# A change to a kernel

A Trainium2 kernel in raw Bass. Each change is traced through the code before it is run; then its result is given, and at the end why.

## The inputs

From the reference program:

~~~python
D_MODEL = 1024
BATCH = 1
SEQ = 256
DEPTH = 2
N_MIXERS = 2
N_POOL_LAYERS = (DEPTH + 1) // 2
N_ATTN_LAYERS = DEPTH // 2
POOL_WINDOWS = (2, 4, 8, 16)
POOL_GROUPS = len(POOL_WINDOWS)
POOL_CH = D_MODEL // POOL_GROUPS
ATTN_PATTERNS = ((128, 1), (512, 4), (2048, 16))
N_ATTN_GROUPS = len(ATTN_PATTERNS)
HEAD_DIM = 64
N_HEADS = D_MODEL // HEAD_DIM
Q_BLOCK = 128
N_EXPERTS = 64
TOP_K = 8
N_EXPERT_GROUPS = 8
TOPK_GROUPS = 4
D_EXPERT = 256
D_SHARED = 256
ROUTED_SCALE = 2.5
EXPERT_ROWS = 256
ALPHA = (2 * DEPTH) ** 0.25
BETA = (8 * DEPTH) ** -0.25
LN_EPS = 1e-5
kernel_name = "hybrid_pool_dilated_attn_moe_deepnorm"
F32 = jnp.float32
_drawn_inputs = setup_inputs
def setup_inputs(seed: int = 0) -> dict:
    key = jax.random.key(seed)
    ks = jax.random.split(key, 22)
    D = D_MODEL
    def nrm(k, shape, std):
        return jax.random.normal(k, shape, F32) * std
    return {
        "x": nrm(ks[0], (BATCH, SEQ, D), 1.0),
        "c": nrm(ks[1], (BATCH, D), 1.0),
        "ada_w": nrm(ks[2], (DEPTH, D, 6 * D), 0.2 * D ** -0.5),
        "ada_b": nrm(ks[3], (DEPTH, 6 * D), 0.02),
        "pool_w_in": nrm(ks[4], (N_POOL_LAYERS, D, D), D ** -0.5),
        "pool_w_grp": nrm(ks[5], (N_POOL_LAYERS, POOL_GROUPS, POOL_CH, POOL_CH), POOL_CH ** -0.5),
        "pool_scale": 1.0 + nrm(ks[6], (N_POOL_LAYERS, D), 0.1),
        "pool_w_out": nrm(ks[7], (N_POOL_LAYERS, D, D), BETA * D ** -0.5),
        "attn_w_in": nrm(ks[8], (N_ATTN_LAYERS, D, N_ATTN_GROUPS * 3 * D), D ** -0.5),
        "attn_w_out": nrm(ks[9], (N_ATTN_LAYERS, D, D), BETA * D ** -0.5),
        "ln1_g": 1.0 + nrm(ks[10], (DEPTH, D), 0.05),
        "ln1_b": nrm(ks[11], (DEPTH, D), 0.02),
        "router_w": nrm(ks[12], (DEPTH, D, N_EXPERTS), D ** -0.5),
        "router_b": nrm(ks[13], (DEPTH, N_EXPERTS), 0.01),
        "exp_w_gu": nrm(ks[14], (DEPTH, N_EXPERTS, D, 2 * D_EXPERT), D ** -0.5),
        "exp_w_down": nrm(ks[15], (DEPTH, N_EXPERTS, D_EXPERT, D), BETA * D_EXPERT ** -0.5),
        "sh_w_gu": nrm(ks[16], (DEPTH, D, 2 * D_SHARED), D ** -0.5),
        "sh_w_down": nrm(ks[17], (DEPTH, D_SHARED, D), BETA * D_SHARED ** -0.5),
        "ln2_g": 1.0 + nrm(ks[18], (DEPTH, D), 0.05),
        "ln2_b": nrm(ks[19], (DEPTH, D), 0.02),
    }
def setup_inputs(seed=0):
    import zlib
    import numpy as np
    out = dict(_drawn_inputs(seed))
    spreads = {}
    factors = {}
    for name, (base, spread) in spreads.items():
        noise = np.random.default_rng([zlib.crc32(name.encode()), seed]).standard_normal(out[name].shape)
        drawn = base * np.exp(spread * noise) if base else spread * noise
        out[name] = __import__('jax').numpy.asarray(drawn.astype(out[name].dtype))
    for name, factor in factors.items():
        out[name] = (out[name] * factor).astype(out[name].dtype)
    return out
~~~

## The kernel

This version passes the check below. Parts that the changes do not touch are left out, as marked.

~~~python
import math
from contextlib import ExitStack
import numpy as np
import concourse.bass as bass
from concourse import mybir
F32 = mybir.dt.float32
F32R = mybir.dt.float32r
BF16 = mybir.dt.bfloat16
I32 = mybir.dt.int32
ALU = mybir.AluOpType
ACT = mybir.ActivationFunctionType
AX = mybir.AxisListType
P = 128
D = 1024
KD = D // P
T = 256
TT = T // P
LAYERS = 2
MODS = 6
# ... lines 20 to 22 left out
NG = 3
DILATIONS = (1, 4, 16)
STEPS = (128, 128, 128)
HD = 64
HEADS = 16
HB = 4
BATCHES = HEADS // HB
BCOL = HB * HD
# ... lines 31 to 37 left out
SLOTS = 64
QUAD = 4
NQ = E // QUAD
OCT = 2 * QUAD
# ... lines 42 to 45 left out
HALF = 512
UNIT = 2048
UNITS = 12
# ... lines 49 to 52 left out
COL_COND, COL_POOL, COL_BIAS, COL_NORM = 0, 8, 16, 80
COL_WORDS = 128
ADA_SLICES = 2 * MODS * LAYERS
# ... lines 56 to 89 left out
        self.engine, self.sem, self.n = engine, sem, 0
# ... lines 91 to 96 left out
def build(nc, a, out):
    ctx = ExitStack()
    with ctx:
        def sb(name, shape, dt=F32):
            return ctx.enter_context(nc.sbuf_tensor(name, shape, dt))
        def sem(name):
            return ctx.enter_context(nc.semaphore(name))
# ... lines 104 to 115 left out
        cols = sb("columns", [P, COL_WORDS])
        scale = sb("h_scale", [P, 4, KD])
# ... lines 118 to 142 left out
        most = sb("most_tokens", [P, 1])
# ... lines 144 to 149 left out
        PS = ctx.enter_context(nc.psum_tensor("psum", [P, 8, HALF], F32))
# ... lines 151 to 153 left out
        def phase(name, byte, shape, dt=F32):
            return nc.alloc_sbuf_tensor_at(name, shape, dt, offset=arena + 4 * UNITS * UNIT + byte)
        def in_route(name, n, shape, dt=F32):
            return nc.alloc_sbuf_tensor_at(name, shape, dt, offset=at_route + 4 * TT * E * n)
        selm = in_route("selection_masked", 0, [P, TT, E])
        lgT = in_route("logits_T", 0, [P, T])
# ... lines 160 to 164 left out
        def in_weights(name, unit, shape, dt=F32, byte=0):
            return nc.alloc_sbuf_tensor_at(name, shape, dt, offset=arena + 4 * UNIT * unit + byte)
        XgT = [slots0, phase("slots_of_tokens1", 0, [P, KD, OCT * SLOTS])]
        at_hT = arena + 4 * (UNITS * UNIT + 12288 + TT * D + 2 * D + KD * OCT * SLOTS)
        tmp = phase("residual_or_h", 0, [P, TT, D])
        hsh = phase("shared_hidden", 8192, [P, TT, HID])
        HTs = phase("shared_hidden_T", 10240, [P, KH, T])
# ... lines 172 to 178 left out
        PT = phase("slots_T", 44032, [P, T], F32R)
        Pm = [phase("slot_matrix0", 45056, [P, TT, OCT * SLOTS], F32R),
              nc.alloc_sbuf_tensor_at("slot_matrix1", [P, TT, OCT * SLOTS], F32R, offset=at_hT + 4096)]
        zT = phase("window_means_T", 0, [P, KD, T])
        u = phase("pool_in", 16384, [P, TT, D])
        y1T = phase("pool_mixed_T", 24576, [P, KD, T])
        more_sums = phase("more_modulation_sums", 8192, [P, 2, HALF])
        w_grp = phase("pool_group_weights", 32768, [P, 4, 2, 2 * P])
        bands = phase("pool_bands", 40960, [P, TT, 4, T])
        ada_late = phase("modulation_weights", 32768, [P, KD, HALF])
        qkv = phase("qkv", 0, [P, 2, NG, 3, HALF])
# ... lines 190 to 197 stand in the diff
            return W[:, u0 * UNIT:(u0 + n) * UNIT]
        ada_slice = [(0, s) for s in (SC1, SH1)] * 2 + [(0, G1)] * 2 + [(0, s) for s in (SC2, SH2)] * 2 + [(0, G2)] * 2
        ada_slice += [(1, s) for s in (SC1, SH1)] * 2 + [(1, G1)] * 2 + [(1, s) for s in (SC2, SH2)] * 2 + [(1, G2)] * 2
        ada_place = [0, 2, 4, 6, "S", 0, 2, 4, 6, "S", "X", "S", 0, 2, 4, 6] + ["S"] * 8
        def ada_half(n):
            return n % 2 if ada_slice[n][1] in (G1, G2) else n % 4 // 2
        def ada_w(n):
            at = ada_place[n]
            if at == "S":
                return slots0
            if at == "X":
                return ada_late
            return units(at, 2).rearrange("p (k n) -> p k n", k=KD)
# ... lines 211 to 217 stand in the diff
            return acc[:, n % 2, :] if n >= 16 or n % 4 < 2 else more_sums[:, n % 4 - 2, :]
        def sums_free(n):
            return max(16, n - 1) if n >= 16 else max(0, n - 3)
        def stage_of(n):
            L, kind = ada_slice[n]
            return 2 * L + (kind in (SC2, SH2))
        w_in = [units(8 + 2 * i, 2).rearrange("p (k n) -> p k n", k=KD // 2) for i in range(2)]
        w_out = units(8, 4).rearrange("p (k n) -> p k n", k=KD)
        def gu_w(s):
            return units(3 * s, 2).rearrange("p (k n) -> p k n", k=KD)
# ... lines 228 to 237 stand in the diff
        ada_mm, ada_copied, ada_acc = sem("ada_mm"), sem("ada_copied"), sem("ada_accumulated")
        sum_mm, sum_read, gate_in = sem("ada_sum_mm"), sem("ada_sum_read"), [sem(f"gate_bias_in{i}") for i in range(2)]
        dve_steps, pool_steps = sem("dve_steps"), sem("pool_steps")
        h_ready, h_act = sem("h_chunk_ready"), sem("h_chunk_ready_act")
# ... lines 242 to 248 left out
        y_ready = sem("mixer_or_experts_ready")
        y_read = sem("y_read")
# ... lines 251 to 255 left out
        logits_mm, sig_ready, mask_ready, rank_mm, sel_used = (sem(n) for n in ("logits_mm", "sig_ready", "mask_ready", "rank_mm", "sel_used"))
        waves_ready = sem("waves_ready")
        sh_gu, sh_silu, sh_h, sh_T, sh_HT, sh_dn = (sem(n) for n in ("sh_gu", "sh_silu", "sh_h", "sh_T", "sh_HT", "sh_dn"))
        shw_in = sem("shared_in")
        raw_in = [sem(f"slice_in{n}") for n in range(RAW)]
        w_hi, w_lo = sem("slice_high"), sem("slice_low")
        dist_in = sem("dist_in")
        proj_mm, proj_copied = sem("proj_mm"), sem("proj_copied")
        s_mm, s_biased, max_ready, p_exp, t_mm = sem("s_mm"), sem("s_biased"), sem("max_ready"), sem("p_exp"), sem("p_T_mm")
        z_ready, p_ready = sem("softmax_inverse_ready"), sem("probabilities_ready")
        pT_act, pT_dve, o_mm, o_ready = sem("pT_act"), sem("pT_dve"), sem("o_mm"), sem("o_ready")
        out_done = sem("out_done")
        class Loop:
            def __init__(self, L):
                self.gu_in = [sem(f"gu_in{L}_{s}") for s in range(QUAD)]
# ... lines 271 to 292 left out
        def proj_of_head(h):
            hb, hh = h // HB, h % HB
            if hb >= BATCHES - 2:
                before, after = ([0, 1], [2]) if hh == 0 else ([3, 4], [5]) if hh == 1 else ([6, 7], [8])
                if h >= HEADS - HB - 1:
                    return [], []
            else:
                before, after = [([0], [1]), ([2], [3]), ([4], [5]), ([6, 7], [8])][hh]
            return [9 * (hb + 1) + j for j in before], [9 * (hb + 1) + j for j in after]
        def scores_late(h):
            return h % HB == HB - 1 and h // HB < BATCHES - 2
        def out_of_head(h):
            return {HEADS - 5: (0, 1), HEADS - 4: (2, 3), HEADS - 3: (4, 5), HEADS - 2: (6,)}.get(h, ())
        def place(h):
            return h // HB, h % HB // 2, h % 2
# ... lines 308 to 314 stand in the diff
            return ((0, 2), (2, 4), (0, 2), (0, 2))[m][t]
        def hT_chunk(m, t, k):
            return PS[:, hT_bank(m, t) + k // 4, k % 4 * P:(k % 4 + 1) * P]
# ... lines 318 to 325 left out
        def o_in(v, h):
            hb, pair, it = place(h)
            return in_order(v, 2 * hb + pair)[:, 2 * it:2 * it + 2]
# ... lines 329 to 334 left out
        def gain(engine, ops, step, n, tiles=range(TT)):
# ... lines 336 to 341 left out
            for t in tiles:
                engine.wait_ge(norm_ready, TT * n + t + 1)
                step(ops.tensor_tensor(x[:, t], x[:, t], lnp[:, 0], ALU.mult))
                step.settle()
                ops.tensor_tensor(x[:, t], x[:, t], lnp[:, 1], ALU.add).then_inc(x_ready[t], 1)
# ... lines 347 to 353 stand in the diff
                L, s = ada_slice[n]
                sp.dma_start(ada_w(n)[:, :, :] if ada_place[n] in ("S", "X") else ada_w(n), a["ada_w"][L, SOURCE[s], ada_half(n)]).then_inc(loaded(n)[0], 16)
            sp.dma_start(cols[:, :], a["cols"]).then_inc(cols_in, 16)
# ... lines 357 to 360 left out
            sp.dma_start(units(8, 2), a["pool_w_in"][0]).then_inc(win_in[0], 16)
            load_ada(2)
            load_ada(3)
            sp.dma_start(units(10, 2), a["pool_w_in"][1]).then_inc(win_in[1], 16)
# ... lines 365 to 367 left out
            sp.wait_ge(ada_mm, 1)
            load_ada(5)
            sp.wait_ge(ada_mm, 2)
            load_ada(6)
            sp.wait_ge(first_u, 1)
            sp.dma_start(units(8, 2), a["pool_w_out"][0]).then_inc(wout_in[0], 16)
            sp.wait_ge(ada_mm, 3)
            load_ada(7)
            sp.wait_ge(u_mm, 4)
            sp.dma_start(units(10, 2), a["pool_w_out"][1]).then_inc(wout_in[1], 16)
            sp.wait_ge(ada_mm, 4)
# ... lines 379 to 386 left out
            def experts(L):
# ... lines 388 to 394 left out
                for e in range(3):
                    if L == 0:
                        sp.wait_ge(ada_acc, (3, 4, 5)[e])
                        if e == 2:
                            sp.wait_ge(ada_acc, 6)
                            load_ada(11)
                            sp.wait_ge(y_ready, 2 * TT)
# ... lines 402 to 422 left out
                nw = sp.value_load(waves[0:1, 0:1], min_val=1, max_val=T // SLOTS)
# ... lines 424 to 428 left out
            nw = experts(0)
            def load_slice(n):
                if n < 9 * BATCHES:
# ... lines 432 to 438 stand in the diff
            halves_before = sp.value_load(waves[0:1, 2:3], min_val=E - 2, max_val=T // SLOTS * E - 2)
            halves = sp.snap(nw * E)
            sp.wait_ge(loops[0].gu_mm, before_last)
# ... lines 442 to 445 left out
            sp.wait_ge(loops[0].gu_mm, pairs)
            load_slice(0)
            load_ada(15)
# ... lines 449 to 457 stand in the diff
                if n in GEMV_LOADS:
                    m = 17 + GEMV_LOADS.index(n)
                    sp.wait_ge(ada_acc, m - 10)
                    load_ada(m)
                sp.wait_ge(w_lo, n - RAW + 1)
                load_slice(n)
            sp.wait_ge(w_lo, SLICES)
            sp.wait_ge(o_ready, HEADS)
            shared(1)
            sp.wait_ge(y_ready, 6 * TT)
# ... lines 468 to 473 left out
        def _(pool):
# ... lines 475 to 487 left out
            pool.wait_ge(ada_mm, 3)
# ... lines 489 to 493 left out
            def lower_h(L):
                pool.wait_ge(y_ready, 2 * TT * (2 * L + 1))
                for t in range(TT):
                    pool.wait_ge(hi_ready, TT * L + t + 1)
                    G.tensor_tensor(hfs[:, 1, t], x[:, t].rearrange("p (q k) -> p k q", k=KD), hfs[:, 0, t].bitcast(F32), ALU.subtract).then_inc(lo_ready, 1)
            def shared_hidden(L):
                for t in range(TT):
                    pool.wait_ge(sh_silu, TT * L + t + 1)
                    G.tensor_tensor(hsh[:, t], hsh[:, t], sgs[:, t], ALU.mult).then_inc(sh_h, 1)
            def first_values(L):
                lo = loops[L]
                if L == 0:
                    pool.wait_ge(ada_mm, 5)
                else:
                    pool.wait_ge(y_ready, 6 * TT)
# ... lines 509 to 516 left out
            pool.wait_ge(y_read, 2 * TT)
# ... lines 518 to 520 left out
            pool.wait_ge(y_read, 4 * TT)
            load_gate(1, 1)
            pool.wait_ge(proj_copied, 1)
            gain(pool, G, step, 1)
            load_norm(2)
            pool.wait_ge(o_ready, HEADS)
# ... lines 527 to 535 left out
        def _(act):
            copy = nc.scalar.copy
            act.wait_ge(cols_in, 16)
            nc.scalar.activation(csil[:, :], cols[:, COL_COND:COL_COND + KD], ACT.Silu).then_inc(cond_ready, 1)
            def ada_copy(n):
                act.wait_ge(ada_mm, ON_PE.index(n) + 1)
                if sums_free(n):
                    act.wait_ge(sum_mm, sums_free(n))
                copy(sums(n), PS[:, sum_bank(n), :]).then_inc(ada_copied, 1)
# ... lines 545 to 552 left out
            for half in range(2):
                act.wait_ge(sum_read, 2 * half + 2)
# ... lines 555 to 558 left out
            for half in range(2):
                for t in range(TT):
                    act.wait_ge(u_mm, 2 * half + t + 1)
                    copy(u[:, t, half * HALF:(half + 1) * HALF], PS[:, u_bank(half, t), :]).then_inc(u_act, 1)
            for g in range(4):
                act.wait_ge(z_mm, g + 1)
                copy(zT[:, 2 * g:2 * g + 2, :], PS[:, z_bank(g), :].rearrange("p (k t) -> p k t", k=2)).then_inc(z_act, 1)
            for k in range(KD):
                act.wait_ge(y1_mm, k // 2 + 1)
                nc.scalar.activation(y1T[:, k, :], PS[:, y1_bank(k // 2), (k % 2) * T:(k % 2 + 1) * T], ACT.Copy,
                                     scale=cols[:, COL_POOL + k:COL_POOL + k + 1]).then_inc(y1_act, 1)
            def load_sqrt():
                nc.scalar.activation(unused[:, :], cst[:, C_ONE:C_ONE + 1], ACT.Sqrt)
            def norm(n, tiles=range(TT)):
                for t in tiles:
# ... lines 574 to 576 left out
                    nc.scalar.activation(x[:, t, :], tmp[:, t, :], ACT.Identity, bias=shift[:, t:t + 1],
                                         scale=rstd[:, t:t + 1]).then_inc(norm_ready, 1)
            def moe(L):
                lo = loops[L]
                m = 2 * L + 1
                def slots_act(b, k, bank):
                    return nc.scalar.activation(XgT[b][:, k, :], PS[:, bank, :], ACT.Identity,
                                                bias=shiftc[:, m, k:k + 1], scale=scale[:, m, k:k + 1])
                def high(t):
                    copy(hfs[:, 0, t], x[:, t].rearrange("p (q k) -> p k q", k=KD)).then_inc(hi_ready, 1)
# ... lines 587 to 591 left out
                act.wait_ge(sum_read, (10, 24)[L])
# ... lines 593 to 600 left out
                nc.scalar.activation(score[:, :, :], PS[:, BGU, T:T + TT * E].rearrange("p (t e) -> p t e", t=TT), ACT.Sigmoid).then_inc(sig_ready, 1)
                for t in range(TT):
                    act.wait_ge(sh_gu, TT * L + t + 1)
                    copy(hsh[:, t], PS[:, t, HID:2 * HID])
                    nc.scalar.activation(sgs[:, t], PS[:, t, 0:HID], ACT.Silu).then_inc(sh_silu, 1)
                for k in (1, 3, 5, 7):
                    if k == 7:
                        act.wait_ge(sh_T, L + 1)
                        copy(HTs[:, :, :], PS[:, 2, :].rearrange("p (k t) -> p k t", k=KH)).then_inc(sh_HT, 1)
# ... lines 610 to 612 left out
                nw = act.value_load(waves[0:1, 0:1], min_val=1, max_val=T // SLOTS)
                with act.Fori(0, nw) as w:
                    with act.Fori(0, NO // 2) as g:
                        for i in range(8):
# ... lines 617 to 620 left out
                            copy(HT[:, :, :], PS[:, BD, 0:KH * P].rearrange("p (k s) -> p k s", k=KH)).then_inc(lo.HT, 1)
# ... lines 622 to 624 left out
                            for half in range(2):
                                act.wait_ge(lo.dn_mm, n * 2 + (half + 1))
                                nc.scalar.activation(yw[:, 0, half * HALF:(half + 1) * HALF], PS[:, BD + half, :], ACT.Copy,
                                                     scale=wslot[:, 0:1]).then_inc(lo.yh, 1)
            moe(0)
            def slice_high(n):
                if n < SLICES:
# ... lines 632 to 638 stand in the diff
            ada_copy(13)
            norm(1, (0,))
            ada_copy(14)
            ada_copy(15)
            norm(1, (1,))
            act.wait_ge(sum_read, 16)
            for t in range(TT):
                act.wait_ge(hT_mm, 8 + 2 * t + 1)
                for k in range(4):
                    last = nc.scalar.activation(tmp[:, t, k * P:(k + 1) * P], hT_chunk(2, t, k), ACT.Identity,
                                                bias=shiftc[:, 2, k:k + 1], scale=scale[:, 2, k:k + 1])
                last.then_inc(h_act, 1)
                act.wait_ge(h_act, t + 1)
                act.wait_ge(h_ready, t + 1)
                for half in range(2):
                    ks = slice(4 * half, 4 * half + 4)
                    copy(tokens_in(hThi, ks, t), tokens_out(t, ks)).then_inc(hT_act, 1)
# ... lines 656 to 666 stand in the diff
            def mixed_high(b):
                act.wait_ge(o_ready, HB * (b + 1))
                copy(hThi[:, 2 * b:2 * b + 2], mixedT[:, 2 * b:2 * b + 2]).then_inc(hT_act, 1)
            def softmax(h):
# ... lines 671 to 675 left out
                for j in range(2):
                    nc.scalar.activation(sp_[:, j], sp_[:, j], ACT.Copy, scale=zinv[:, j:j + 1]).then_inc(p_ready, 1)
            for n in range(9):
                projected(n)
            softmax(0)
            for h in range(HEADS):
                before, after = proj_of_head(h)
                for n in before:
                    projected(n)
                act.wait_ge(t_mm, h + 1)
                copy(pT[:, 0], PS[:, 2, :]).then_inc(pT_act, 1)
                if h < HEADS - 1 and not scores_late(h):
                    softmax(h + 1)
                for n in after:
                    projected(n)
                if scores_late(h):
                    softmax(h + 1)
                if h == HEADS - HB - 1:
                    mixed_high(BATCHES - 2)
                if h >= HEADS - HB:
                    act.wait_ge(o_mm, h + 1)
                    copy(o_in(hThi, h), o_out()).then_inc(hT_act, 1)
                if h == HEADS - HB:
# ... lines 699 to 703 left out
        def _(dve):
            step = Steps(dve, dve_steps)
            V = nc.vector
            copy = V.tensor_copy
            dve.wait_ge(cond_ready, 1)
            copy(crep[:, :, :], csil[:, :, None].broadcast_to([P, KD, 32])).then_inc(ident_ready, 1)
            dve.wait_ge(const_in, 16)
            copy(trib, cst[:, C_TRI:C_TRI + P])
            V.tensor_tensor(ident2[:, :], ident[:, 0:E], ident[:, E:P], ALU.add)
            V.memset(onesb, 1.0).then_inc(ident_ready, 1)
            def gemv(n, part=None):
                if part in (None, 0):
                    dve.wait_ge(*loaded(n))
                    dve.wait_ge(sum_mm, sums_free(n))
                for k in range(KD) if part is None else range(4 * part, 4 * part + 4):
                    if k == 0:
                        last = V.tensor_scalar(sums(n), ada_w(n)[:, 0, :], csil[:, 0:1], None, ALU.mult)
                    else:
                        last = V.scalar_tensor_tensor(sums(n), ada_w(n)[:, k, :], csil[:, k:k + 1], sums(n),
                                                      ALU.mult, ALU.add)
                    if k == KD - 1:
                        last.then_inc(ada_acc, 1)
                    else:
                        step(last)
                        step.settle()
            def ada_final(n):
                dve.wait_ge(sum_mm, n + 1)
                L, kind = ada_slice[n]
                half = ada_half(n)
                if kind in (G1, G2):
                    i = 0 if kind == G1 else 1
                    dve.wait_ge(gate_in[i], 16 * (L + 1))
                    g = gate[:, i, half * HALF:(half + 1) * HALF]
                    V.scalar_tensor_tensor(g, PS[:, sum_bank(n), :], 1.0, g, ALU.add, ALU.add).then_inc(sum_read, 1)
                    return
                m = stage_of(n)
                ks = slice(4 * half, 4 * half + 4)
                at = COL_BIAS + (2 * m + (kind in (SH1, SH2))) * KD + 4 * half
                bias = cols[:, at:at + 4]
                total = PS[:, sum_bank(n), 0:4]
                at = COL_NORM + 2 * (m - 1) * KD + 4 * half
                if m == 0:
                    if kind == SC1:
                        V.scalar_tensor_tensor(scale[:, 0, ks], total, 1.0, bias, ALU.add, ALU.add).then_inc(sum_read, 1)
                    else:
                        V.tensor_tensor(shiftc[:, 0, ks], total, bias, ALU.add).then_inc(sum_read, 1)
                elif kind in (SC1, SC2):
                    step(V.scalar_tensor_tensor(modc[:, :], total, 1.0, bias, ALU.add, ALU.add))
                    step.settle()
                    step(V.tensor_tensor(scale[:, m, ks], modc[:, :], cols[:, at:at + 4], ALU.mult))
                    V.tensor_tensor(shiftc[:, m, ks], modc[:, :], cols[:, at + KD:at + KD + 4], ALU.mult).then_inc(sum_read, 1)
                else:
                    dve.wait_ge(sum_read, n)
                    step(V.tensor_tensor(shiftc[:, m, ks], shiftc[:, m, ks], bias, ALU.add))
                    step.settle()
                    V.tensor_tensor(shiftc[:, m, ks], total, shiftc[:, m, ks], ALU.add).then_inc(sum_read, 1)
# ... lines 760 to 765 left out
            for half in range(2):
                for n in (2 * half, 2 * half + 1):
                    ada_final(n)
                dve.wait_ge(sum_read, 2 * half + 2)
# ... lines 770 to 778 left out
            def residual(n, t, b):
# ... lines 780 to 782 left out
                dve.wait_ge(y_ready, count)
                V.tensor_tensor(y, y, gate[:, n % 2, c], ALU.mult).then_inc(y_read, 1)
                dve.wait_ge(y_read, count)
# ... lines 786 to 788 left out
            def variance(n, t):
# ... lines 790 to 792 left out
                V.tensor_scalar(mv[:, t, 1:2], mv[:, t, 1:2], EPS, None, ALU.add).then_inc(var_ready, 1)
            def deviation(n, t):
# ... lines 795 to 797 left out
                V.scalar_tensor_tensor(shift[:, t:t + 1], mv[:, t, 0:1], -1.0, rstd[:, t:t + 1], ALU.mult, ALU.mult).then_inc(stat_ready, 1)
            def norm(n):
                dve.wait_ge(sum_read, (6, 12, 18, 24)[n])
# ... lines 801 to 820 left out
            def route(L):
                dve.wait_ge(rb_in, 16 * (L + 1))
                dve.wait_ge(sig_ready, L + 1)
                V.tensor_tensor(sel[:, :, :], score[:, :, :], bc_t(rb[:, :]), ALU.add).then_inc(sel_used, 1)
# ... lines 825 to 862 left out
                copy(maskb[:, :, :], mask[:, :, :]).then_inc(mask_ready, 1)
# ... lines 864 to 897 left out
                copy(waves[:, 0:1], more[:, :]).then_inc(waves_ready, 1)
                dve.wait_ge(waves_ready, L + 1)
            def slot_matrix(lo, b, first):
# ... lines 901 to 904 left out
                copy(idw[:, b, :, P:].rearrange("p t (e i) -> p t e i", i=2), w.bitcast(F32)).then_inc(lo.P, 1)
            def moe(L):
                lo = loops[L]
                m = 2 * L + 1
                def slots_dve(b, k, bank):
                    return V.tensor_scalar(XgT[b][:, k, :], PS[:, bank, :], scale[:, m, k:k + 1], shiftc[:, m, k:k + 1], ALU.mult, ALU.add)
                dve.wait_ge(sum_read, (10, 24)[L])
# ... lines 912 to 914 left out
                copy(lgT[:, :], PS[:, BGU, 0:T]).then_inc(logits_T, 1)
# ... lines 916 to 923 left out
                nw = dve.value_load(waves[0:1, 0:1], min_val=1, max_val=T // SLOTS)
                with dve.Fori(0, nw) as w:
                    with dve.Fori(0, NO // 2) as g:
                        for i in range(8):
                            n = (w * (NO // 2) + g) * 8 + i
                            dve.wait_ge(lo.silu, n + 1)
                            V.tensor_tensor(hx[:, :], sg[:, :], PS[:, BGU, HID:2 * HID], ALU.mult).then_inc(lo.h, 1)
                            dve.wait_ge(lo.tr, n + 1)
                            copy(PT[:, :].rearrange("p (t n) -> p t n", t=TT), slots_T()[:, :, 0:P])
                            for j in range(2):
                                s = slice(j * SLOTS, (j + 1) * SLOTS)
                                c = P + 2 * (2 * (i % 4) + j)
                                last = V.tensor_reduce(wslot[s, :], slots_T()[s, :, c:c + 2], AX.XY, ALU.add)
# ... lines 937 to 940 left out
                            for half in range(2):
                                dve.wait_ge(lo.yh, n * 2 + (half + 1))
                                c = slice(half * HALF, (half + 1) * HALF)
                                V.scalar_tensor_tensor(yw[:, 1, c], PS[:, BD + half, :], wslot[:, 0:1], yw[:, 0, c].bitcast(F32),
                                                       ALU.mult, ALU.subtract).then_inc(lo.yl, 1)
# ... lines 946 to 948 left out
                    V.tensor_scalar(rank[:, :, :], rank[:, :, :], -float(SLOTS), None, ALU.add).then_inc(lo.rank, 1)
# ... lines 950 to 953 left out
            def slice_low(n):
                if n < SLICES:
                    dve.wait_ge(w_hi, n + 1)
                    slice_lower(V, n)
            slice_low(0)
            for n in range(12, 16):
                ada_final(n)
            dve.wait_ge(sum_read, 16)
            for t in range(TT):
                dve.wait_ge(hT_mm, 8 + 2 * t + 2)
                for k in range(4, 8):
                    last = V.tensor_scalar(tmp[:, t, k * P:(k + 1) * P], hT_chunk(2, t, k), scale[:, 2, k:k + 1], shiftc[:, 2, k:k + 1],
                                           ALU.mult, ALU.add)
                last.then_inc(h_ready, 1)
                for half in range(2):
# ... lines 969 to 982 stand in the diff
                hb, pair, it = place(h)
                dve.wait_ge(s_mm, h + 1)
                for j in range(2):
                    for g, (c0, c1) in enumerate(((0, 256), (256, 384), (384, 512))):
                        last = V.scalar_tensor_tensor(PS[:, j, c0:c1], distT[:, it, c0:c1], -slope(g, hb * HB + 2 * pair + j),
                                                      PS[:, j, c0:c1], ALU.mult, ALU.add)
# ... lines 989 to 995 left out
            def mixed_low(b):
                dve.wait_ge(hT_act, 8 + b + 1)
                two = slice(2 * b, 2 * b + 2)
                V.tensor_tensor(hTlo[:, two], mixedT[:, two], hThi[:, two].bitcast(F32), ALU.subtract).then_inc(hT_dve, 1)
            head_scores(0)
            softmax_inverse(0)
# ... lines 1002 to 1011 stand in the diff
                    softmax_inverse(h + 1)
                for n in before:
# ... lines 1014 to 1021 stand in the diff
                else:
                    dve.wait_ge(hT_act, h)
                    V.tensor_tensor(o_in(hTlo, h), o_out(), o_in(hThi, h).bitcast(F32), ALU.subtract).then_inc(o_ready, 1)
# ... lines 1025 to 1027 left out
                if h == HEADS - HB - 2:
                    for b in range(BATCHES - 2):
                        mixed_low(b)
                if h == HEADS - HB - 1:
                    mixed_low(BATCHES - 2)
                if h == HEADS - HB:
                    slice_low(SLICES - 1)
                for n in after:
                    slice_low(n + 3)
                if gemv_of_head(h) is not None and h != HEADS - HB - 1:
                    gemv(*gemv_of_head(h))
# ... lines 1039 to 1043 left out
        def _(pe):
            mm = nc.tensor.matmul
            def ada(n):
                pe.wait_ge(*loaded(n))
                if bank_read(n):
                    pe.wait_ge(sum_read, bank_read(n))
                for k in range(KD):
                    cg = 32 * (k % 4)
                    last = mm(PS[cg:cg + 32, sum_bank(n), :], crep[:, k, :], ada_w(n)[:, k, :], start=k < 4, stop=k >= 4, tile_position=(0, cg))
                last.then_inc(ada_mm, 1)
            def ada_sum(n):
                on_pe = n in ON_PE
                if on_pe:
                    pe.wait_ge(ada_copied, ON_PE.index(n) + 1)
                else:
                    pe.wait_ge(ada_acc, ON_DVE.index(n) + 1)
                if bank_read(n):
                    pe.wait_ge(sum_read, bank_read(n))
                one = cst[:, C_SEL:C_SEL + 1] if on_pe else cst[:, C_ONE:C_ONE + 1]
                if ada_slice[n][1] in (G1, G2):
                    mm(PS[:, sum_bank(n), :], one.broadcast_to([P, P]), sums(n), start=True, stop=True).then_inc(sum_mm, 1)
                    return
                for k in range(4):
                    last = mm(PS[:, sum_bank(n), k:k + 1], sums(n)[:, k * P:(k + 1) * P], one, start=True, stop=True)
                last.then_inc(sum_mm, 1)
# ... lines 1069 to 1084 left out
            ada_sum(0)
            ada(1)
            ada_sum(1)
            def pool_u(half, t, part):
                for k in range(4 * part, 4 * part + 4):
                    last = mm(PS[:, u_bank(half, t), :], hT[:, k, t * P:(t + 1) * P], w_in[part][:, k - 4 * part, half * HALF:(half + 1) * HALF],
# ... lines 1091 to 1127 left out
            for t in range(TT):
                for half in range(2):
# ... lines 1130 to 1135 left out
                    last.then_inc(y_ready, 1)
                for n in (6 + 2 * t, 7 + 2 * t):
                    ada_sum(n)
            def moe(L):
# ... lines 1140 to 1162 left out
                for t in range(TT):
# ... lines 1164 to 1166 left out
                    if t == 0:
# ... lines 1168 to 1172 left out
                        mm(PS[:, BGU, 2 * E:3 * E], onesb, maskb[:, 1], start=False, stop=True).then_inc(rank_mm, 1)
# ... lines 1174 to 1189 left out
                pe.wait_ge(sum_read, (12, 24)[L])
# ... lines 1191 to 1208 left out
                with pe.Fori(0, nw) as w:
                    with pe.Fori(0, NO // 2) as g:
                        it = w * (NO // 2) + g
                        for i in range(8):
# ... lines 1213 to 1221 left out
                            for k in range(KD):
                                for j in range(2):
                                    s0 = (2 * pair + j) * SLOTS
                                    last = mm(PS[j * SLOTS:(j + 1) * SLOTS, BGU, :], XgT[ob][:, k, s0:s0 + SLOTS], gu_w(ws + j)[:, k, :],
# ... lines 1226 to 1237 left out
                            for t in range(TT):
                                last = mm(slots_T()[:, t, 0:P + 2 * OCT], Pm[ob][:, t, slots], idw[:, ob, t, :],
# ... lines 1240 to 1246 left out
                            for half in range(2):
                                for k in range(KH):
                                    for j in range(2):
                                        last = mm(PS[j * SLOTS:(j + 1) * SLOTS, BD + half, :], HT[:, k, j * SLOTS:(j + 1) * SLOTS],
# ... lines 1251 to 1258 left out
                scatter(y_ready)
# ... lines 1260 to 1262 left out
            ada_sum(12)
            ada_sum(13)
            transpose_h(2, 0)
            ada_sum(14)
            ada_sum(15)
            transpose_h(2, 1)
            def three(out, parts, first, last):
                mm(out, *parts(0, 0), start=first, stop=False)
                mm(out, *parts(1, 0), start=False, stop=False)
                return mm(out, *parts(0, 1), start=False, stop=last)
            def project(n):
                j = n % 9
                if n >= 2:
                    pe.wait_ge(proj_copied, n - 1)
                if n == 0:
                    pe.wait_ge(sum_read, 16)
                    pe.wait_ge(hT_act, 7)
                    pe.wait_ge(hT_dve, 7)
                pe.wait_ge(w_lo, n + 1)
                w = wr[n % 3]
                for c in range(2):
                    for k in range(KD):
# ... lines 1285 to 1294 stand in the diff
                n = 9 * BATCHES + q
                pe.wait_ge(w_lo, n + 1)
                if c < 6:
                    pe.wait_ge(hT_act, 8 + q + 1)
                    pe.wait_ge(hT_dve, 8 + q + 1)
                else:
                    pe.wait_ge(o_ready, HEADS - HB + 2 * (c - 5))
                w = wr[n % 3][:, :, :, :].rearrange("p w k n -> p w (k n)").rearrange("p w (k n) -> p w k n", k=2)
                for t in range(TT):
                    for half in range(2):
                        def parts(ph, pw):
                            return (hThi, hTlo)[ph][:, c, t * P:(t + 1) * P], w[:, pw, k, half * HALF:(half + 1) * HALF]
                        last = three(PS[:, mixer_bank(2, t) + half, :], parts, c == 0, c == KD - 1)
                        if c == KD - 1:
                            last.then_inc(y_ready, 1)
                if k == 1 and c < KD - 1:
                    last.then_inc(proj_mm, 1)
            for n in range(9):
                project(n)
                if n in (4, 8):
                    ada_sum(16 + n // 8)
            def scores(h):
                hb, pair, it = place(h)
                if h % HB == 0:
                    pe.wait_ge(proj_copied, 9 * (hb + 1))
                if h:
                    pe.wait_ge(p_exp, 2 * h)
                own = slice(pair * T + it * P, pair * T + (it + 1) * P)
                for g in range(NG):
                    keys = slice(pair * T, (pair + 1) * T) if g == 0 else own
                    c0 = 0 if g == 0 else T + (g - 1) * P
                    for j in range(2):
                        r = slice(j * HD, (j + 1) * HD)
                        last = mm(PS[:, j, c0:c0 + keys.stop - keys.start], qkv[r, hb % 2, g, 0, own], qkv[r, hb % 2, g, 1, keys],
                                  start=True, stop=True, tile_position=(j * HD, 0))
                last.then_inc(s_mm, 1)
            scores(0)
            for h in range(HEADS):
                hb, pair, it = place(h)
# ... lines 1334 to 1350 stand in the diff
                        last = nc.tensor.transpose(PS[:, 2 + j, c * P:(c + 1) * P], sp_[:, j, c * P:(c + 1) * P], ident)
                last.then_inc(t_mm, 1)
                for n in after:
# ... lines 1354 to 1366 stand in the diff
                        v = qkv[:, hb % 2, (0, 0, 1, 2)[c], 2, col:col + HD]
                        last = mm(PS[j * HD:(j + 1) * HD, 2, 0:P], v, pT[:, j, c * P:(c + 1) * P], start=c == 0, stop=c == 3,
                                  tile_position=(0, j * HD))
# ... lines 1370 to 1376 left out
def packed(v):
# ... lines 1378 to 1384 left out
    columns = np.arange(D).reshape(P, KD).T.reshape(-1)
# ... lines 1386 to 1390 left out
    cols = np.zeros((P, COL_WORDS), np.float32)
    cols[:, COL_COND:COL_COND + KD] = by_column(v["c"][0])
    cols[:, COL_POOL:COL_POOL + KD] = v["pool_scale"][0].reshape(KD, P).T
    for m in range(4):
        for i, s in enumerate(((1, 0), (4, 3))[m % 2]):
            at = COL_BIAS + (2 * m + i) * KD
            cols[:, at:at + KD] = by_column(v["ada_b"][m // 2][s * D:(s + 1) * D])
    for n, (g, b, L) in enumerate((("ln1_g", "ln1_b", 0), ("ln2_g", "ln2_b", 0), ("ln1_g", "ln1_b", 1))):
        for i, name in enumerate((g, b)):
            at = COL_NORM + (2 * n + i) * KD
            cols[:, at:at + KD] = by_column(v[name][L])
    v["cols"] = cols
# ... lines 1403 to 1405 left out
    v["attn_w_in"] = p_k(v["attn_w_in"][0], BCOL).reshape(9, BATCHES, P, KD * BCOL)
    v["attn_w_out"] = v["attn_w_out"][0].reshape(BATCHES, 2, P, D).transpose(0, 2, 1, 3).reshape(BATCHES, P, UNIT)
    v["bands"] = v["bands"].reshape(TT, P, 4, T).transpose(1, 0, 2, 3).reshape(P, UNIT)
    v["dist"] = v["dist"].reshape(TT, P, HALF).transpose(1, 0, 2).reshape(P, TT * HALF)
    return v
def kernel(**inputs):
# ... lines 1412 to 1421 left out
    out = nc.dram_tensor("out_x", (1, T, D), mybir.dt.float32, kind="ExternalOutput").ap()
# ... lines 1423 to 1425 left out
~~~

## The check

Each version is built for the chip and then run in the instruction-level simulator with its race detector on. The run must end, and the outputs must be finite and agree with the reference within bounds. A version can fail by a data race, a semaphore race, a deadlock, NaN or inf, wrong values, a read of memory that it has not written, or a refusal by the build. The simulator fills memory that was never written with NaN and refuses most reads of bytes that still belong to an earlier tile.

## Change 1, to the kernel above

~~~diff
--- before.py
+++ after.py
@@ -190,8 +190,9 @@
         sp_ = phase("scores", 36864, [P, TT, HALF])
         mixedT = phase("mixed_heads_T", 40960, [P, KD, T])
         wr = [in_weights(f"slice_parts{i}", u0, [P, 2, KD, BCOL], F32R) for i, u0 in enumerate((0, 2, 6))]
-        hTlo = in_weights("h_transposed_low", 4, [P, KD, T], F32R)
-        hThi = nc.alloc_sbuf_tensor_at("h_transposed_high", [P, KD, T], F32R, offset=at_hT)
+        hparts = in_weights("h_transposed_parts", 4, [P, 2, KD, T], F32R)
+        hThi, hTlo = hparts[:, 0], hparts[:, 1]
+        raw_extra = nc.alloc_sbuf_tensor_at("slice_raw", [P, KD, BCOL], F32, offset=at_hT)
         distT = in_weights("distances", 11, [P, TT, HALF])
         pT = in_weights("probabilities_T", 11, [P, TT, HALF], byte=4096)
         def units(u0, n):
@@ -211,7 +212,7 @@
         def loaded(n):
             return ada_in[ada_place[n]], 16 * ada_place[:n + 1].count(ada_place[n])
         def sum_bank(n):
-            return 3 if n == ADA_SLICES - 1 else 5 if n >= 16 else (6, 7, 4, 5)[n - 12] if n >= 12 else 6 + n % 2
+            return 3 if n >= 18 else n - 16 if n >= 16 else (6, 7, 4, 5)[n - 12] if n >= 12 else 6 + n % 2
         def bank_read(n):
             return n if n >= 16 else 0 if n < 2 else min(n - 1, 12)
         def sums(n):
@@ -228,10 +229,16 @@
         def dn_w(s):
             return units(3 * s + 2, 1).rearrange("p (k n) -> p k n", k=KH)
         RAW = 4
-        RAW_UNITS = (9, 10, 5, 8)
+        RAW_UNITS = (9, 10, None, 8)
         SLICES = 9 * BATCHES + 4
         def slice_w(n):
+            if RAW_UNITS[n % RAW] is None:
+                return raw_extra[:, :, :]
             return units(RAW_UNITS[n % RAW], 1).rearrange("p (k n) -> p k n", k=KD)
+        def proj_banks(n):
+            return slice(4 + 2 * (n % 2), 6 + 2 * (n % 2))
+        def is_query(n):
+            return n < 9 * BATCHES and n % 9 % 3 == 0
         x_in, cols_in, const_in = sem("x_in"), sem("cols_in"), sem("const_in")
         ident_ready, cond_ready = sem("ident_ready"), sem("cond_ready")
         ada_in = {u0: sem(f"ada_in{u0}") for u0 in (0, 2, 4, 6, "S", "X")}
@@ -308,7 +315,7 @@
         def gemv_of_head(h):
             return (18 + h // 2, h % 2) if h < 12 else None
         def sum_of_head(h):
-            return 17 + h // 2 if h % 2 == 0 and 2 <= h <= 10 else None
+            return 17 + h // 2 if h % 2 == 0 and 2 <= h <= 10 else ADA_SLICES - 1 if h == HEADS - 2 else None
         def mixer_bank(n, t):
             return ((4, 0), (0, 2), (6, 4), (0, 2))[n][t]
         def hT_bank(m, t):
@@ -347,7 +354,8 @@
             for t in tiles:
                 engine.wait_ge(x_ready[t], n + 1)
         def slice_lower(ops, n):
-            ops.tensor_tensor(wr[n % 3][:, 1], slice_w(n), wr[n % 3][:, 0].bitcast(F32), ALU.subtract).then_inc(w_lo, 1)
+            ops.scalar_tensor_tensor(wr[n % 3][:, 1], slice_w(n), HD ** -0.5 if is_query(n) else 1.0, wr[n % 3][:, 0].bitcast(F32),
+                                     ALU.mult, ALU.subtract).then_inc(w_lo, 1)
         @block.sync
         def _(sp):
             def load_ada(n):
@@ -432,7 +440,7 @@
                     src = a["attn_w_in"][n % 9, n // 9]
                 else:
                     src = a["attn_w_out"][n - 9 * BATCHES]
-                sp.dma_start(units(RAW_UNITS[n % RAW], 1), src).then_inc(raw_in[n % RAW], 16)
+                sp.dma_start(slice_w(n), src.rearrange("p (k n) -> p k n", k=KD)).then_inc(raw_in[n % RAW], 16)
             GEMV_LOADS = (9, 13, 19, 24, 28, 33, 39)
             pairs = sp.snap(nw * (E // 2))
             before_last = sp.value_load(waves[0:1, 1:2], min_val=E // 2 - 1, max_val=T // SLOTS * (E // 2) - 1)
@@ -449,9 +457,9 @@
             load_slice(1)
             sp.wait_ge(loops[0].dn_mm, halves)
             load_slice(3)
-            sp.wait_ge(ada_mm, 9)
+            sp.wait_ge(y_ready, 4 * TT)
+            sp.wait_ge(y_read, 2 * TT + 1)
             load_slice(2)
-            sp.wait_ge(y_ready, 4 * TT)
             sp.dma_start(distT[:, :, :], a["dist"].rearrange("p (t n) -> p t n", t=TT)).then_inc(dist_in, 16)
             load_ada(16)
             for n in range(RAW, SLICES):
@@ -632,7 +640,7 @@
                     act.wait_ge(raw_in[n % RAW], 16 * (n // RAW + 1))
                     if n >= 3:
                         act.wait_ge(proj_mm, n - 2)
-                    copy(wr[n % 3][:, 0], slice_w(n)).then_inc(w_hi, 1)
+                    nc.scalar.activation(wr[n % 3][:, 0], slice_w(n), ACT.Copy, scale=HD ** -0.5 if is_query(n) else 1.0).then_inc(w_hi, 1)
             load_sqrt()
             ada_copy(12)
             slice_high(0)
@@ -656,11 +664,8 @@
             slice_high(1)
             slice_high(2)
             def projected(n):
-                hb, j = n // 9, n % 9
-                act.wait_ge(proj_mm, n + 1)
-                nc.scalar.activation(qkv[:, hb % 2, j // 3, j % 3], PS[:, 6 + n % 2, :], ACT.Copy,
-                                     scale=HD ** -0.5 if j % 3 == 0 else 1.0).then_inc(proj_copied, 1)
                 if n == 9 * BATCHES - 1:
+                    act.wait_ge(proj_mm, 9 * BATCHES)
                     for b in range(BATCHES - 2):
                         mixed_high(b)
                 slice_high(n + 3)
@@ -969,14 +974,23 @@
                     ks = slice(4 * half, 4 * half + 4)
                     dve.wait_ge(hT_act, 5 + 2 * t + half)
                     V.tensor_tensor(tokens_in(hTlo, ks, t), tokens_out(t, ks), tokens_in(hThi, ks, t).bitcast(F32), ALU.subtract).then_inc(hT_dve, 1)
-            for n in range(1, 12):
-                slice_low(n)
-                if n in (3, 4):
-                    gemv(16, n - 3)
-                if n == 7:
+            def projected(n):
+                hb, j = n // 9, n % 9
+                dve.wait_ge(proj_mm, n + 1)
+                sums_of = PS[:, proj_banks(n), :]
+                V.tensor_tensor(qkv[:, hb % 2, j // 3, j % 3].rearrange("p (c t) -> p c t", c=2), sums_of[:, :, 0:T], sums_of[:, :, T:2 * T],
+                                ALU.add).then_inc(proj_copied, 1)
+            slice_low(1)
+            slice_low(2)
+            for n in range(9):
+                projected(n)
+                if n in (1, 2):
+                    gemv(16, n - 1)
+                if n == 5:
                     ada_final(16)
-                if n in (7, 8):
-                    gemv(17, n - 7)
+                if n in (5, 6):
+                    gemv(17, n - 5)
+                slice_low(n + 3)
             ada_final(17)
             dve.wait_ge(dist_in, 16)
             def head_scores(h):
@@ -1002,10 +1016,10 @@
             for h in range(HEADS):
                 before, after = proj_of_head(h)
                 early = h < HEADS - 1 and not scores_late(h)
+                for n in before:
+                    projected(n)
                 if early:
                     head_scores(h + 1)
-                if (n := sum_of_head(h)) is not None:
-                    ada_final(n)
                 dve.wait_ge(t_mm, h + 1)
                 copy(pT[:, 1], PS[:, 3, :]).then_inc(pT_dve, 1)
                 if early:
@@ -1014,8 +1028,10 @@
                     slice_low(n + 3)
                 if h == HEADS - HB - 1:
                     gemv(*gemv_of_head(h))
-                if h == HEADS - 2:
-                    ada_final(ADA_SLICES - 1)
+                for n in after:
+                    projected(n)
+                if (n := sum_of_head(h)) is not None:
+                    ada_final(n)
                 dve.wait_ge(o_mm, h + 1)
                 if h < HEADS - HB:
                     copy(o_in(mixedT, h), o_out()).then_inc(o_ready, 1)
@@ -1285,10 +1301,14 @@
                         if n == 0 and c == 0 and k == 4:
                             pe.wait_ge(hT_act, 8)
                             pe.wait_ge(hT_dve, 8)
-                        def parts(ph, pw):
-                            h, cols = (hThi, hTlo)[ph], slice(c * P, (c + 1) * P)
-                            return (w[:, pw, k, cols], h[:, k, :]) if j % 3 < 2 else (h[:, k, cols], w[:, pw, k, :])
-                        last = three(PS[:, 6 + n % 2, c * T:(c + 1) * T], parts, k == 0, k == KD - 1)
+                        cols = slice(c * P, (c + 1) * P)
+                        both = PS[:, proj_banks(n).start + c, :]
+                        if j % 3 < 2:
+                            mm(both, w[:, 0, k, cols], hparts[:, :, k, :], start=k == 0, stop=False)
+                            last = mm(both[:, 0:T], w[:, 1, k, cols], hThi[:, k, :], start=False, stop=k == KD - 1)
+                        else:
+                            mm(both, hThi[:, k, cols], w[:, :, k, :], start=k == 0, stop=False)
+                            last = mm(both[:, 0:T], hTlo[:, k, cols], w[:, 0, k, :], start=False, stop=k == KD - 1)
                 last.then_inc(proj_mm, 1)
             def out_project(c):
                 q, k = c // 2, c % 2
@@ -1334,17 +1354,14 @@
                 before, after = proj_of_head(h)
                 for n in before:
                     project(n)
-                n = sum_of_head(h)
-                if n is not None:
-                    ada_sum(n)
                 if h < HEADS - 1 and not scores_late(h):
                     scores(h + 1)
                 if h:
                     pe.wait_ge(pT_act, h)
                     pe.wait_ge(pT_dve, h)
                     pe.wait_ge(o_ready, h)
-                if h == HEADS - 1:
-                    pe.wait_ge(sum_read, ADA_SLICES)
+                    if sum_of_head(h - 1) is not None:
+                        pe.wait_ge(sum_read, sum_of_head(h - 1) + 1)
                 for j in range(2):
                     pe.wait_ge(p_ready, 2 * h + j + 1)
                     for c in range(4):
@@ -1354,13 +1371,12 @@
                     project(n)
                 for c in out_of_head(h):
                     if c == 0:
-                        pe.wait_ge(sum_read, ADA_SLICES - 1)
                         pe.wait_ge(proj_copied, 9 * BATCHES)
                     out_project(c)
                 pe.wait_ge(pT_act, h + 1)
                 pe.wait_ge(pT_dve, h + 1)
-                if h == HEADS - 2:
-                    ada_sum(ADA_SLICES - 1)
+                if sum_of_head(h) is not None:
+                    ada_sum(sum_of_head(h))
                 for c in range(4):
                     for j in range(2):
                         col = (0, 1, it, it)[c] * BCOL + (2 * pair + j) * HD
~~~

### Trace

1. The hunks in order.
 - `hparts` puts `hThi` and `hTlo` side by side from unit 4, and `raw_extra` takes the old `hThi` address.
 - `sum_bank` becomes 0 and 1 for sums 16 and 17, and 3 from 18 on.
 - `RAW_UNITS[2]` becomes None; `proj_banks` gives banks 4-5 (even n) or 6-7 (odd n); `is_query` is new.
 - `sum_of_head` also gives 23 at head 14.
 - `slice_lower` and `slice_high` apply the query scale.
 - The slice DMA uses `slice_w(n)`, and `load_slice(2)` waits on `y_ready` and `y_read`.
 - ACT loses the projection copy, and DVE gains `projected` with `proj_copied`.
 - DVE and PE move the modulation sums within the head loop; `project` issues two matmuls per k instead of three.
 - PE waits on `sum_read` before transposes, and loses the two older `sum_read` waits.

2. Space of `hparts`: 2·8·256·4 = 16384 bytes, two units of 8192 bytes, so units 4 and 5. `wr` holds units 0-1, 2-3 and 6-7, raw slices 8, 9 and 10, and distances and `pT` unit 11. Unit 5 was raw slot 2, now gone. `raw_extra` is 8·256·4 = 8192 bytes, exactly what the old `hThi` took at `at_hT`. No new overlap appears among these names.

3. Could `load_slice(2)` hit live bytes at `at_hT`? It waits for `y_ready` 8 and `y_read` 5. `slot_matrix1` lies at `at_hT + 4096`, and its last reader is inside the expert loop on PE, ahead of the scatter that raises `y_ready` to 8. That PE increment closes the Pm reads on PE. Other tenants of that address are in lines left out. For progress, `y_read` 5 comes from the first residual of norm 1, which precedes slices 1 and 2 on DVE, so no cycle shows here.

4. The projection arithmetic: at k=0 the first matmul starts all 512 columns of one bank with w_hi times (h_hi, h_lo). The second adds w_lo times h_hi to columns 0:256. For j%3 == 2 the wide one is h_hi times (w_hi, w_lo), and h_lo times w_hi is added. Adding the two column halves gives all three products. `both` is 2 KiB, one bank. The last wide matmul has `stop=False`, and the Trainium skill (PSUM) says `last_mm` has no observable effect. Scaling the query weights by 1/8 in both high and low parts equals scaling the output. `slice_lower` computes raw·1/8 minus high, which is consistent.

5. Is the new DVE add legal? `V.tensor_tensor(qkv..., sums_of[:, :, 0:T], sums_of[:, :, T:2 * T], ALU.add)` takes both tensor inputs from PSUM. The Trainium skill (PSUM) says that VectorE may take at most one tensor input from PSUM, and that with two the second reads as zeros with no error reported. So on the chip the low-order products in columns 256:512 would be dropped. This is a real fault. Whether the builder refuses it is not shown, and the stated behaviour is silent. It stands as a refusal risk.

6. First trips of the projection. PE project(0) waits `w_lo` 1 and project(1) waits `w_lo` 2. DVE runs slice_low(1) and slice_low(2), then projected(0) waits `proj_mm` 1 and raises `proj_copied` to 1. project(2) waits `proj_copied` 1 before banks 4-5 are reused. slice_low(3) needs slice_high(3), which waits `proj_mm` 1. project(3) waits `w_lo` 4 and `proj_copied` 2. All of these advance.

7. The gemv sums in that loop. DVE does gemv(16) after projected(1) and projected(2). SP reaches load 17 at n=9, after waits up to `w_lo` 5 and `ada_acc` 7. slice_low(4) follows projected(1), and gemv(16) ends after projected(2), so gemv(17) at 5 and 6 gets its weights. PE runs ada_sum(16) after project(4), and DVE reads it after projected(5). project(5) lies between and its `w_lo` 6 comes from slice_low(5) after projected(2). No deadlock.

8. Banks 0 and 1 now hold sums 16 and 17. What keeps scores(0) off them? For bank 0, ada_sum(17) waits `bank_read(17)` = 17, so ada_final(16) has read bank 0 before PE continues. That bank is closed by `pe.wait_ge(sum_read, bank_read(n))`.

9. Bank 1: after project(8), PE issues ada_sum(17), which writes `PS[:, 1, :]` whole, because slices 16 and 17 are G1. Then comes scores(0). Its only wait is `pe.wait_ge(proj_copied, 9 * (hb + 1))`, value 9; `if h:` skips `p_exp`. For j=1 it writes `PS[:, 1, ...]` in columns 0:256, 256:384 and 384:512.

10. The DVE side: projected(8) raises `proj_copied` to 9, next slice_low(11) waits `w_hi` 12 and makes a full-slice subtraction, and only then ada_final(17) waits `sum_mm` 18 and reads `PS[:, 1, :]`, raising `sum_read` to 18. The value 9 is thus reached before the read, and PE never waits `sum_read` 18 ahead of scores(0). The next such wait is in ada_sum(18) at head 2. DVE queue order protects nothing, since the increment PE waits on is the earlier one. PE writes bank 1 with nothing ordering it against the gate read. Before the change the sum was in bank 5, outside the score banks.

11. The head loop: ada_sum(18) at head 2 writes bank 3 after `pT_dve` 3, so the copy of bank 3 is over. The next transposes wait `sum_read` 19 through `sum_of_head(h - 1)`. Head 14 gives sum 23, and head 15 waits `sum_read` 24. DVE reads after its `after` projections and before `o_mm`, matching PE's order. Its gemv inputs finish at heads 1 through 11. These close.

12. out_project writes banks 6, 7, 4 and 5. With sums moved to bank 3, the removed wait on `ADA_SLICES - 1` has no bank to protect there, and `proj_copied` 36 still guards the projection reads. At head 3, PE projects 15, 16 and 17, and DVE drains 15 and 16 before `t_mm` and 17 afterwards. project(17) needs `proj_copied` 16, given by projected(15). No stall.

13. Weighing: the unordered pair on bank 1, PE scores(0) against DVE ada_final(17), exists on every schedule and would be flagged as a data race, with gate half 1 of layer 1 likely overwritten too. The double PSUM input of step 5 is the rival: a builder check would stop the version sooner, and otherwise it gives lost low parts. As no printed line shows such a check, the forecast is the race on PSUM bank 1.

Verdict before the run: it fails with a data race (chance of passing: 4 in 100).

### Result

The version was refused by the build.

~~~text
AssertionError: tensor_tensor: in0 and in1 cannot both be in PSUM; an instruction reads at most one non-scalar input from PSUM (copy one to SBUF first)
  line 1439, in kernel: build(nc, aps, out)
  line 708, in build: @block.vector
  line 986, in _: projected(n)
  line 981, in projected: V.tensor_tensor(qkv[:, hb % 2, j // 3, j % 3].rearrange("p (c t) -> p c t", c=2), sums_of[:, :, 0:T], sums_of[:, :, T:2 * T],
~~~

## Trying a fix

Step 5 found the refusal: in `projected`, in0 `sums_of[:, :, 0:T]` and in1 `sums_of[:, :, T:2 * T]` both lie in PSUM. One half must go through SBUF, and the destination in `qkv` can hold it. The patch also orders the bank 1 pair of step 10.

~~~diff
--- before.py
+++ after.py
@@ -979,6 +979,8 @@
                 dve.wait_ge(proj_mm, n + 1)
                 sums_of = PS[:, proj_banks(n), :]
-                V.tensor_tensor(qkv[:, hb % 2, j // 3, j % 3].rearrange("p (c t) -> p c t", c=2), sums_of[:, :, 0:T], sums_of[:, :, T:2 * T],
-                                ALU.add).then_inc(proj_copied, 1)
+                values = qkv[:, hb % 2, j // 3, j % 3].rearrange("p (c t) -> p c t", c=2)
+                step(copy(values, sums_of[:, :, 0:T]))
+                step.settle()
+                V.tensor_tensor(values, values, sums_of[:, :, T:2 * T], ALU.add).then_inc(proj_copied, 1)
             slice_low(1)
             slice_low(2)
@@ -1349,4 +1351,5 @@
                                   start=True, stop=True, tile_position=(j * HD, 0))
                 last.then_inc(s_mm, 1)
+            pe.wait_ge(sum_read, 18)
             scores(0)
             for h in range(HEADS):
~~~

Each add now has one PSUM input; `step.settle()` orders the copy before it, and `proj_copied` still follows both reads. Waiting for `sum_read` 18 keeps `scores(0)` off bank 1, and `ada_final(17)` needs nothing from the scores, so no cycle arises. No space is added. PE code, traced later, could still be refused over the matmul operands of two blocks, and left-out tenants of `at_hT` remain a risk. Chance of passing: 72 in 100.

The patched version passed the check.

The run confirms that the build accepts the version, its later matmul operands included, and that it passes the check; it was not run on a chip. The patch cures the operand fault. The wait for `sum_read` 18 was not tested alone, though steps 9 and 10 support its need; it gives up the overlap of `scores(0)` with `ada_final(17)`. Each projection now costs DVE two instructions. ACT could instead make the first copy, with DVE waiting for its increment before the add.

## Why change 1 failed

The deciding rule is that a VectorE instruction reads at most one tensor input from PSUM. It stands in the message and on the Trainium skill's PSUM page. Before the change the three products were summed in PSUM by the matmuls, and a single ACT copy read that sum, so no instruction here had a second PSUM operand.

On a chip. The build refuses this version, so no program exists and nothing reaches a chip.

The trace in hindsight. Step 5 found the line and the rule, then left it as "a refusal risk" because "Whether the builder refuses it is not shown". Step 13 ranked it below the race for want of a printed check. The listed ways to fail include a refusal by the build, and the build runs before any simulation. The message shows that the build checks this rule, so the refusal came ahead of the data race that step 13 and the verdict forecast.

Steps 9 and 10 describe a race that the printed lines support: `proj_copied` 9 comes before the gate read of bank 1, and `scores(0)` waits for nothing later. The refusal kept it from being run. The patched version mends both faults at once, so its pass agrees with that reading but does not show the race by itself.

To carry over. For any VectorE instruction that a change adds or alters, count the tensor inputs that come from PSUM; pointer scalars do not count. Two of them break a stated operand rule, and a refusal by the build comes before any race found in simulation.
